# A change to a kernel

A Trainium2 kernel in raw Bass. Each change is traced through the code before it is run; then its result is given, and at the end why.

## The inputs

From the reference program:

~~~python
D_MODEL = 1024
BATCH = 1
SEQ = 2048
DEPTH = 1
DEC_BATCH = 8
DEC_SEQ = 4
PAST_LEN = 8192
PAGE_SIZE = 128
HEAD_DIM = 64
MIX_WIDTH = D_MODEL
N_HEADS_SB = (MIX_WIDTH // HEAD_DIM) // 2
N_HEADS_DIL = MIX_WIDTH // HEAD_DIM - N_HEADS_SB
W_SB = N_HEADS_SB * HEAD_DIM
W_DIL = N_HEADS_DIL * HEAD_DIM
DILATIONS = ((128, 1), (512, 4), (2048, 16))
W_MAX = max(w for w, _ in DILATIONS)
ROT_DIM = HEAD_DIM // 4
ROPE_THETA = 500000.0
Q_BLOCK = 128
PLE_DIM = 256
SB_BIAS_INIT = -8.0
EPS = 1e-6
kernel_name = "hymba_stickbreak_dilated_decoder_step"
_drawn_inputs = setup_inputs
def setup_inputs(seed: int = 0) -> dict:
    key = jax.random.key(seed)
    ks = jax.random.split(key, 24)
    f32 = jnp.float32
    n_pages = PAST_LEN // PAGE_SIZE
    n_used = DEC_BATCH * n_pages
    n_phys = n_used + max(1, n_used // 4)
    n_buf = min(W_MAX, PAST_LEN)
    nrm = lambda k, shp, sc=1.0: jax.random.normal(k, shp, f32) * sc
    page_table = jax.random.permutation(ks[0], n_phys)[:n_used].reshape(DEC_BATCH, n_pages).astype(jnp.int32)
    return {
        "x_prompt": nrm(ks[1], (BATCH, SEQ, D_MODEL)),
        "x_sample": nrm(ks[2], (DEC_BATCH, DEC_SEQ, D_MODEL)),
        "cache_k_sb": nrm(ks[3], (DEPTH, n_phys, PAGE_SIZE, N_HEADS_SB, HEAD_DIM)),
        "cache_v_sb": nrm(ks[4], (DEPTH, n_phys, PAGE_SIZE, N_HEADS_SB, HEAD_DIM)),
        "cache_k_win": nrm(ks[5], (DEPTH, DEC_BATCH, n_buf, N_HEADS_DIL, HEAD_DIM)),
        "cache_v_win": nrm(ks[6], (DEPTH, DEC_BATCH, n_buf, N_HEADS_DIL, HEAD_DIM)),
        "page_table": page_table,
        "p_prompt": nrm(ks[7], (DEPTH, BATCH, SEQ, PLE_DIM)),
        "p_sample": nrm(ks[8], (DEPTH, DEC_BATCH, DEC_SEQ, PLE_DIM)),
        "attn_norm": 1.0 + nrm(ks[9], (DEPTH, D_MODEL), 0.02),
        "w_in": nrm(ks[10], (DEPTH, D_MODEL, 4 * MIX_WIDTH), D_MODEL ** -0.5),
        "sb_bias": SB_BIAS_INIT + nrm(ks[18], (DEPTH, N_HEADS_SB), 0.1),
        "q_norm_dil": 1.0 + nrm(ks[11], (DEPTH, HEAD_DIM), 0.02),
        "k_norm_dil": 1.0 + nrm(ks[12], (DEPTH, HEAD_DIM), 0.02),
        "out_norm_sb": 1.0 + nrm(ks[13], (DEPTH, W_SB), 0.02),
        "out_norm_dil": 1.0 + nrm(ks[14], (DEPTH, W_DIL), 0.02),
        "w_out": nrm(ks[15], (DEPTH, MIX_WIDTH, D_MODEL), MIX_WIDTH ** -0.5),
        "w_ple": nrm(ks[16], (DEPTH, PLE_DIM, D_MODEL), PLE_DIM ** -0.5),
        "w_ple_gate": nrm(ks[17], (DEPTH, D_MODEL, D_MODEL), D_MODEL ** -0.5),
    }
def setup_inputs(seed=0):
    import zlib
    import numpy as np
    out = dict(_drawn_inputs(seed))
    spreads = {}
    factors = {'attn_norm': 2.82,
     'q_norm_dil': 8.0,
     'k_norm_dil': 3.121,
     'out_norm_sb': 8.0,
     'out_norm_dil': 8.0}
    for name, (base, spread) in spreads.items():
        noise = np.random.default_rng([zlib.crc32(name.encode()), seed]).standard_normal(out[name].shape)
        drawn = base * np.exp(spread * noise) if base else spread * noise
        out[name] = __import__('jax').numpy.asarray(drawn.astype(out[name].dtype))
    for name, factor in factors.items():
        out[name] = (out[name] * factor).astype(out[name].dtype)
    return out
~~~

## The kernel

This version passes the check below. Parts that the changes do not touch are left out, as marked.

~~~python
import math
import concourse.bass as bass
from concourse import mybir
from contextlib import ExitStack
F32 = mybir.dt.float32
F32R = mybir.dt.float32r
I32 = mybir.dt.int32
ALU = mybir.AluOpType
ACT = mybir.ActivationFunctionType
AX = mybir.AxisListType
P = 128
D = 1024
SEQ = 2048
DEC_B, DEC_S = 8, 4
NS = DEC_B * DEC_S
H, DH = 8, 64
W = H * DH
PAIRS = H // 2
# ... lines 19 to 22 left out
TILES = SEQ // P
KC = D // P
# ... lines 25 to 28 left out
class Mem:
# ... lines 30 to 40 left out
    def sem(self, name):
        self.used.append(self.nc.alloc_semaphore(name=f"{self.tag}_{name}"))
        return self.used[-1]
    def sems(self, name, n):
        return [self.sem(f"{name}{i}") for i in range(n)]
# ... lines 46 to 48 left out
        engine=mybir.EngineType.Activation, ins=[], outs=[]))
def flat(ap):
    n = len(ap.shape)
    if n == 5:
        return ap.rearrange("a b s h d -> (a b s) (h d)")
    return ap
def hold(eng, sem, value):
    eng.wait_ge(sem, value)
    if not isinstance(value, int):
        eng.sem_inc(TICK[0], 1)
TICK = [None]
def steps(eng, body):
    for item in (0, 1, 2):
        body(item, item % 2, item // 2)
    with eng.Fori(1, TILES // 2 - 1) as o:
        body(1 + 2 * o, 1, o)
        body(2 + 2 * o, 0, o + 1)
    for item in (TILES - 1, TILES):
        body(item, item % 2, item // 2)
def following(item, slot, use):
    return item + 1, 1 - slot, use + slot
def first(item):
# ... lines 71 to 83 stand in the diff
    C0 = half * GROUPS * W
    C1 = GROUPS * W
    QK_STEPS = 6
    ctx = ExitStack()
    with ctx:
# ... lines 89 to 103 left out
        else:
            x_in = m.sb("x_in", [P, 2, D])
            junk = m.sb("junk", [P, D])
            ident = m.sb("ident", [P, P])
            ps_T = m.ps("ps_T", [P, 2, 512])
        ps_G = m.ps("ps_G", [P, GROUPS, 512])
        w_loaded = m.sems("w_loaded", 4)
        w_hi_done = m.sem("w_hi_done")
        w_split = m.sem("w_split")
        consts = m.sem("consts")
        norm_loaded = m.sem("norm_loaded")
        mhalf_set = m.sem("mhalf_set")
        x_loaded = m.sems("x_loaded", 2)
        grp_done = m.sem("grp_done")
        evacuated = m.sem("evacuated")
        stored = [m.sems(f"stored{g}_", 2) for g in range(GROUPS)]
# ... lines 120 to 156 left out
        def loaded(eng, c):
            if c < AHEAD:
                eng.wait_ge(ahead_loaded[c], 16)
            else:
                eng.wait_ge(w_loaded[c % 4], 16 * ((c - AHEAD) // 4 + 1))
        def kept(item, slot):
            n = rows_of(item)
            by_chunk = "p (c r) -> p c r"
            hi, lo, scale = t["xT_hi"][bass.ts(item, P), :], t["xT_lo"][bass.ts(item, P), :], t["x_scale"][bass.ts(item, P), :]
# ... lines 166 to 170 left out
        def _(sp):
# ... lines 172 to 174 left out
            if not mixer_b:
                sp.dma_start(ident[:, :], t["ident"][:, :]).then_inc(consts, 16)
# ... lines 177 to 186 left out
            if mixer_b:
                for i, n in enumerate(("q_norm_dil", "k_norm_dil")):
                    sp.dma_start(g_qk[:, i, :], t[n][0:1, :].to_broadcast([P, DH])).then_inc(consts, 16)
                sp.dma_start(rope[:, :, :], t["rope"].rearrange("n p r -> p n r")).then_inc(consts, 16)
            def load(item, slot):
                n = rows_of(item)
                sp.dma_start(x_in[0:n, slot, :], x_p[bass.ts(item - 1, P), :]).then_inc(x_loaded[slot], 16)
            def body(item, slot, use):
# ... lines 195 to 201 stand in the diff
                                .then_inc(ahead_loaded[c], 16)
                if not last(item) and mixer_b:
# ... lines 204 to 233 left out
        def _(pool):
            nc.gpsimd.memset(mhalf[:, :], -0.5).then_inc(mhalf_set, 1)
            hold(pool, mhalf_set, 1)
            def rms(item, slot, use):
# ... lines 238 to 242 left out
                nc.gpsimd.tensor_scalar(stat[0:n, slot, 1:2], stat[0:n, slot, 0:1], 1.0 / D, EPS,
                                        ALU.mult, ALU.add).then_inc(mean_done, 1)
# ... lines 245 to 271 left out
        def _(dve):
            dve.wait_ge(norm_loaded, 16)
            def split(c):
                k, cols = c // 2, slice((c % 2) * D, (c % 2 + 1) * D)
# ... lines 276 to 279 left out
            def low_parts(item, slot, use):
# ... lines 281 to 283 left out
                for b in range(2):
                    dve.wait_ge(hi_done, 2 * item + b + 1)
                    src = ps_T[:, b, :].rearrange("p (c r) -> p c r", r=P)[:, :, 0:n]
# ... lines 287 to 331 left out
        def _(act):
            load_exp_ln_table(nc, act)
            act.wait_ge(norm_loaded, 16)
            def high_w(c):
                k, cols = c // 2, slice((c % 2) * D, (c % 2 + 1) * D)
# ... lines 337 to 339 left out
            def high_parts(item, slot, use):
# ... lines 341 to 346 left out
                for b in range(2):
                    act.wait_ge(x_turned, 2 * item + b + 1)
                    src = ps_T[:, b, :].rearrange("p (c r) -> p c r", r=P)[:, :, 0:n]
                    nc.scalar.activation(xT_hi[:, slot, 4 * b:4 * b + 4, 0:n], src, ACT.Copy).then_inc(hi_done, 1)
            def body(item, slot, use):
# ... lines 352 to 356 left out
                for g in range(GROUPS):
# ... lines 358 to 361 left out
                    nc.scalar.activation(out[0:n, slot, g * W:(g + 1) * W], ps_G[0:n, g, :], ACT.Copy,
                                         scale=stat[0:n, slot, r:r + 1]).then_inc(evacuated, 1)
# ... lines 364 to 380 left out
        def _(pe):
            def turn(item, slot, use):
# ... lines 383 to 392 left out
            def body(item, slot, use):
# ... lines 394 to 398 left out
                if first(item):
                    for k in range(KC):
                        pe.wait_ge(w_split, 2 * k + 2)
                        for g in range(GROUPS):
                            cols = slice(g * W, (g + 1) * W)
# ... lines 404 to 414 left out
                for g in range(GROUPS):
                    if not first(item):
                        pe.wait_ge(evacuated, GROUPS * item - GROUPS + g + 1)
                    for k in range(KC):
                        cols = slice(g * W, (g + 1) * W)
# ... lines 420 to 426 left out
                    if g == 1 and not last(item) and not mixer_b:
                        turn(*following(item, slot, use))
            if not mixer_b:
                pe.wait_ge(consts, 16)
                turn(0, 0, 0)
            steps(pe, body)
def stick_breaking_prompt(nc, t, held, pair_loaded, dil_qk_loaded):
    QT = 512 // P
    NQ = TILES // QT
    STEPS = []
    for Q in range(NQ):
        for s in range(QT * Q + QT):
# ... lines 439 to 445 stand in the diff
        return (g // NP,) + STEPS[g % NP]
    def first_col(g):
        p, Q, j, s = step(g)
        return max(0, j - QT * Q) * P
    def diagonal(g):
        p, Q, j, s = step(g)
        return j >= QT * Q
    def scaled_to(g):
# ... lines 454 to 480 stand in the diff
        ident = m.sb("ident", [P, P])
        ident_r = m.sb("ident_r", [P, P], F32R)
# ... lines 483 to 494 left out
        qk_in = held[:, :].rearrange("p (a n d) -> p a n d", a=2, d=P)
        v_all = m.sb("v_all", [P, TILES, W])
        T_hi = m.sb("T_hi", [P, 2, 2, SEQ], F32R)
        T_lo = m.sb("T_lo", [P, 2, 2, SEQ], F32R)
        el = m.sb("el", [P, 2, 2, 512])
        sp_ = m.sb("sp", [P, 2, 2, 512])
# ... lines 501 to 503 left out
        E = m.sb("E", [P, 3, 512])
        LE = m.sb("LE", [P, 2, 512])
        acc = m.sb("acc", [P, 2, 512])
        o_out = m.sb("o_out", [P, 2, TILES, P])
# ... lines 508 to 518 stand in the diff
        z_done = m.sem("z_done")
        exp_done = m.sem("exp_done")
        ln_done = m.sem("ln_done")
# ... lines 522 to 527 left out
        a_done = m.sem("a_done")
        av_done = m.sem("av_done")
        L_read = m.sem("L_read")
        acc_done = m.sem("acc_done")
# ... lines 532 to 553 stand in the diff
            else:
# ... lines 555 to 575 stand in the diff
                sp.dma_start(o_rows[:, tiles, (PAIRS - 1) * P:PAIRS * P],
                             o_out[:, (PAIRS - 1) % 2, tiles, :]).then_inc(o_stored, 16)
            sp.wait_ge(o_stored, 16 * (PAIRS - 1 + NQ))
        @block.gpsimd
        def _(pool):
            nc.gpsimd.memset(zeros[:, :], 0.0).then_inc(zeroed, 1)
            nc.gpsimd.memset(lift[:, :], 0.0).then_inc(zeroed, 1)
            pool.wait_ge(zeroed, 2)
            for r in range(0, P, 32):
                nc.gpsimd.memset(lift[r:r + 1, :], 1.0).then_inc(zeroed, 1)
            def high(g):
                c, b = first_col(g), g % 2
                for h in range(2):
                    pool.wait_ge(sp_done, 2 * g + h + 1)
# ... lines 590 to 602 stand in the diff
            dve.wait_ge(zeroed, 6)
            nc.vector.tensor_copy(lift_r[:, :], lift[:, :]).then_inc(set_up, 1)
            nc.vector.tensor_scalar(later_r[:, :], suffix[:, 0, :], -NEG, None, ALU.mult).then_inc(set_up, 1)
            dve.wait_ge(set_up, 5)
            nc.vector.tensor_tensor(bias_lo[:, :], bias[:, :], bias_hi[:, :].bitcast(F32), ALU.subtract).then_inc(set_up, 1)
            dve.wait_ge(set_up, 6)
            for h in range(2):
                for n, part in enumerate((bias_hi, bias_lo)):
                    r = slice(h * DH + 32 * n, h * DH + 32 * n + 32)
                    nc.vector.tensor_copy(bias_at[r, :], part[r, h:H:2].bitcast(F32)).then_inc(set_up, 1)
            dve.wait_ge(set_up, 10)
            for h in range(2):
                nc.vector.tensor_copy(all_r[:, h, (1 - h) * DH:(2 - h) * DH], zeros[:, 0:DH]).then_inc(set_up, 1)
# ... lines 616 to 626 stand in the diff
                    dve.wait_ge(ln_done, g + 1)
                if g >= 2:
                    dve.wait_ge(lo_done, 2 * g + h - 3)
                nc.vector.scalar_tensor_tensor(out=sp_[:, b, h, c:512], in0=Z[:, z(g), h, c:512], scalar=LINEAR,
                                               in1=el[:, b, h, c:512], op0=ALU.max, op1=ALU.min).then_inc(sp_done, 1)
            def low(g, h):
                c, b = first_col(g), g % 2
                dve.wait_ge(hi_done, 2 * g + h + 1)
                nc.vector.tensor_tensor(sp_lo[:, b, h, c:512], sp_[:, b, h, c:512],
                                        sp_hi[:, b, h, c:512].bitcast(F32), ALU.subtract).then_inc(lo_done, 1)
            def scale(g):
                p, Q, j, s = step(g)
                c, c0 = first_col(g), 512 if s == 0 else first_col(g - 1)
                dve.wait_ge(av_done, g + 1)
                if s == 0 and NQ * p + Q >= 2:
                    dve.wait_ge(o_turned, NQ * p + Q - 1)
                if c < c0:
                    op = nc.vector.tensor_copy(acc[:, Q % 2, c:c0], L[:, c:c0])
                if c0 < 512:
                    dve.wait_ge(E_done, scaled_to(g))
                    op = nc.vector.tensor_tensor(LE[:, g % 2, c0:512], L[:, c0:512], E[:, g % 3, c0:512], ALU.mult)
                op.then_inc(L_read, 1)
            def add(g):
                p, Q, j, s = step(g)
                if s > 0:
                    c0 = first_col(g - 1)
                    dve.wait_ge(L_read, g + 1)
                    if scaled_to(g) > 1:
# ... lines 655 to 692 stand in the diff
                if g >= 2:
                    act.wait_ge(sp_done, 2 * g - 2)
                nc.scalar.activation(el[:, g % 2, :, c:512], Z[:, z(g), :, c:512], ACT.Exp).then_inc(exp_done, 1)
            def ln(g):
                c = first_col(g)
                act.wait_ge(exp_done, g + 1)
                nc.scalar.activation(el[:, g % 2, :, c:512], el[:, g % 2, :, c:512], ACT.Ln, bias=1.0).then_inc(ln_done, 1)
            def weights(g):
                c = first_col(g)
                act.wait_ge(sum_done, 2 * g + 2)
                if g >= 2:
                    act.wait_ge(av_done, g - 1)
                nc.scalar.activation(a[:, g % 2, :, c:512], Z[:, z(g), :, c:512], ACT.Exp).then_inc(a_done, 1)
            def left(g):
                c0 = first_col(g - 1)
                act.wait_ge(total_done, totals_to(g - 1))
# ... lines 709 to 750 stand in the diff
                    nc.tensor.matmul(Z[:, z(g), h, c:512], lift_r[r, :], bias_row[r, p, c:512], start=True, stop=False,
                                     skip_group_check=True)
                if diagonal(g):
                    for h in range(2):
                        nc.tensor.matmul(Z[:, z(g), h, c:c + P], ident_r[:, :], later_r[:, :], start=False, stop=False,
                                         skip_group_check=True)
                for n, (kt, qt) in enumerate(((T_hi, T_hi), (T_lo, T_hi), (T_hi, T_lo))):
                    for h in range(2):
                        r = slice(h * DH, (h + 1) * DH)
                        mm = nc.tensor.matmul(Z[:, z(g), h, c:512], kt[r, p % 2, 1, keys], qt[r, p % 2, 0, qs],
                                              start=False, stop=(n == 2), skip_group_check=True)
                        if n == 2:
                            mm.then_inc(z_done, 1)
            def sums(g):
                c, b = first_col(g), g % 2
                for h in range(2):
                    pe.wait_ge(hi_done, 2 * g + h + 1)
                    nc.tensor.matmul(Z[:, z(g), h, c:512], suf_r[:, :], sp_hi[:, b, h, c:512], start=False,
                                     stop=False, skip_group_check=True)
                for h in range(2):
                    pe.wait_ge(lo_done, 2 * g + h + 1)
                    nc.tensor.matmul(Z[:, z(g), h, c:512], suf_r[:, :], sp_lo[:, b, h, c:512], start=False,
                                          stop=True, skip_group_check=True).then_inc(sum_done, 1)
            def totals(g):
                c, b, (p, Q, j, s) = first_col(g), g % 2, step(g)
                if j == 0:
                    return
                if scaled_to(g) > 0:
                    pe.wait_ge(E_done, scaled_to(g))
                for n, part in enumerate((sp_hi, sp_lo)):
                    for h in range(2):
                        mm = nc.tensor.matmul(total[:, c:512], all_r[:, h, :], part[:, b, h, c:512],
                                              start=(s == 0 and n == 0 and h == 0), stop=(j == 1 and n == 1 and h == 1),
                                              skip_group_check=True)
                mm.then_inc(total_done, 1)
            def weigh(g):
                c, (p, Q, j, s) = first_col(g), step(g)
                if p == 0 and s == 0 and Q < 2:
                    pe.wait_ge(v_loaded[Q], 16)
                pe.wait_ge(a_done, g + 1)
                if g > 0:
                    pe.wait_ge(L_read, g)
                for h in range(2):
# ... lines 794 to 817 stand in the diff
        sp.dma_start(view[:, i, :, :], src.rearrange("(n p) c -> p n c", p=P)[:, :, p * P:(p + 1) * P]).then_inc(loaded, 16)
def paged_constants(held):
    C, views, at = H * DEC_S, {}, 0
    for name, rows, shape in (("ident", P, (P,)), ("own", P, (W,)), ("pick", P, (DEC_S,)), ("newer", P, (P,)),
# ... lines 822 to 824 left out
        view = held[0:rows, at:at + size]
        views[name] = view.rearrange("p (a b) -> p a b", a=shape[0]) if len(shape) == 2 else view
        at += size
    return views
def load_paged_constants(sp, t, held, loaded):
    v = paged_constants(held)
    sp.dma_start(v["qk_new"][:, 0, :], t["q_sb_s"]).then_inc(loaded, 16)
    sp.dma_start(v["qk_new"][:, 1, :], flat(t["k_sb_s"])).then_inc(loaded, 16)
    sp.dma_start(v["v_new"], flat(t["v_sb_s"])).then_inc(loaded, 16)
    for name, src in (("ident", "ident"), ("own", "own_head4"), ("pick", "pick4"), ("newer", "newer"), ("every", "every"),
                      ("spread", "spread"), ("fresh", "fresh")):
        sp.dma_start(v[name], t[src]).then_inc(loaded, 16)
    for c in range(P // DEC_S):
        h = c % H
        sp.dma_start(v["bias"][c * DEC_S:(c + 1) * DEC_S, :], t["sb_bias"][0:1, h:h + 1].to_broadcast([DEC_S, 1])) \
            .then_inc(loaded, 16)
def dilated_prompt(nc, t, held, dil_qk_loaded, paged_loaded):
    DILS = (1, 4, 16)
# ... lines 843 to 847 left out
    NI = len(ITEMS)
    G = NI * PAIRS
    FILLS = 8
    CLOSES = [br == 2 or x % 4 == 2 for br, x in ITEMS]
    GROUPS = sum(CLOSES)
# ... lines 853 to 880 left out
    with ctx:
        m = Mem(nc, ctx, "dil")
        ident = m.sb("ident", [P, P])
# ... lines 884 to 888 left out
        T_hi = m.sb("T_hi", [P, 2, 2, SEQ], F32R)
        T_lo = m.sb("T_lo", [P, 2, 2, SEQ], F32R)
# ... lines 891 to 896 left out
        o_out = m.sb("o_out", [P, 2, TILES, P])
        Z = m.ps("Z", [P, 4, 512])
        ps_T = m.ps("ps_T", [P, 2, 512])
        O = m.ps("O", [P, 512])
        OB = m.ps("OB", [P, 512])
        ident_loaded = m.sem("ident_loaded")
        masks_loaded = m.sem("masks_loaded")
        consts_r = m.sem("consts_r")
        v_loaded = m.sems("v_loaded", 2)
        qk_odd_loaded = m.sem("qk_odd_loaded")
        turned = m.sem("turned")
        turn_hi = m.sem("turn_hi")
        turn_lo = m.sem("turn_lo")
# ... lines 910 to 917 left out
        o_turned = m.sem("o_turned")
# ... lines 919 to 928 left out
        def _(sp):
            sp.dma_start(ident[:, :], t["ident"][:, :]).then_inc(ident_loaded, 16)
            def load_v(b):
                p, br = b // NB, b % NB
                cols, runs = slice(p * P, (p + 1) * P), TILES // DILS[br]
# ... lines 934 to 951 left out
        def _(pool):
            def store(b):
                p, br = b // NB, b % NB
                cols, runs = slice(p * P, (p + 1) * P), TILES // DILS[br]
# ... lines 956 to 971 left out
        def _(dve):
# ... lines 973 to 976 left out
            def low(p, f, src):
                dve.wait_ge(turn_hi, FILLS * p + f + 1)
                cols = slice((f % 4) * 512, (f % 4 + 1) * 512)
# ... lines 980 to 1005 left out
            def put_out(g):
                p, br, x = item(g)
                b, x4 = branch(g), x - x % 4
                dve.wait_ge(o_turned, group(g) + 1)
                dve.wait_ge(inv_done, group(g) + 1)
                if x4 == 0 and b >= 2:
                    dve.wait_ge(stored[b % 2], 2 * 16 * dmas_to(b - 2))
                nc.vector.tensor_tensor(o_out[:, b % 2, x4:x4 + 4, :].rearrange("p n (h d) -> p (n h) d", d=DH),
                                        OB[:, :].rearrange("p (n d) -> p n d", d=DH),
                                        inv[:, group(g) % 2, :, :].rearrange("p n h -> p (n h)").unsqueeze(2)
                                        .to_broadcast([P, 8, DH]), ALU.mult).then_inc(o_scaled, 1)
                if ends(g):
                    dve.wait_ge(ln_done, b + 1)
                    nc.vector.tensor_tensor(lse[:, b % 2, :, :], lse[:, b % 2, :, :], keep[:, b % 2, 0, :, :],
                                            ALU.subtract).then_inc(lse_done, 1)
# ... lines 1021 to 1035 left out
        def _(act):
            load_exp_ln_table(nc, act)
            def high(p, f, src):
                act.wait_ge(turned, FILLS * p + f + 1)
                nc.scalar.activation(T_hi[:, p % 2, f // 4, (f % 4) * 512:(f % 4 + 1) * 512], src, ACT.Copy).then_inc(turn_hi, 1)
# ... lines 1041 to 1045 left out
            def weights(g):
                p, br, x = item(g)
                b, nt = branch(g), count(g)
                w = 512 // nt
                for h in range(2):
                    act.wait_ge(max_done, 2 * g + h + 1)
                    if g >= 2:
                        act.wait_ge(pt_done[h], g - 1)
                    for n in range(nt):
                        cols = slice(n * w, (n + 1) * w)
                        e = nc.scalar.activation(sc[:, g % 2, h, cols], Z[:, 2 * (g % 2) + h, cols], ACT.Exp,
                                                 bias=keep[:, b % 2, 0, x + n, h:h + 1],
                                                 accum_out=keep[:, b % 2, 1, x + n, h:h + 1])
                    e.then_inc(exp_done, 1)
# ... lines 1060 to 1134 left out
            def turn_out(g):
                pe.wait_ge(oT_copied, group(g) + 1)
                for n in range(4):
                    tr = nc.tensor.transpose(OB[:, n * P:(n + 1) * P], oT[:, n * P:(n + 1) * P], ident[:, :])
                tr.then_inc(o_turned, 1)
# ... lines 1140 to 1168 left out
def stick_breaking_sample(nc, t, held, paged_loaded):
    C = H * DEC_S
    NC = 4
    GP = 4
# ... lines 1173 to 1176 left out
    RING = 2 * NC
    LANES = PAGE // GP
    GROUPS = PAGES // GP
    TB = 4
    ctx = ExitStack()
    with ctx:
        m = Mem(nc, ctx, "sbs")
        views = paged_constants(held)
        ident, own, pick, newer, every, spread, bias, fresh, qk_new, v_new = (
            views[n] for n in ("ident", "own", "pick", "newer", "every", "spread", "bias", "fresh", "qk_new", "v_new"))
        every_table = m.sb("every_table", [P, DEC_B * PAGES], I32)
        page_f = m.sb("page_f", [P, DEC_B * GROUPS])
        rows = m.sb("rows", [P, DEC_B * GROUPS], I32)
# ... lines 1190 to 1203 left out
        sp_ = m.sb("sp", [P, CK])
        S = m.sb("S", [P, CK])
# ... lines 1206 to 1212 left out
        Z = m.ps("Z", [P, 512])
        AT = m.ps("AT", [P, 512])
# ... lines 1215 to 1227 left out
        k_loaded = m.sems("k_loaded", RING)
        v_loaded = m.sems("v_loaded", RING)
# ... lines 1230 to 1242 left out
        a_done = m.sem("a_done")
# ... lines 1244 to 1419 left out
            def weights(n):
                act.wait_ge(arg_done, n + 1)
                nc.scalar.activation(a[:, :], a[:, :], ACT.Exp).then_inc(a_done, 1)
# ... lines 1423 to 1500 left out
            def weigh(n):
                b, s = n // NSB, n % NSB
                for j in range(NC):
                    q = NC * n + j
                    pe.wait_ge(v_loaded[q % RING], 16 * (q // RING + 1))
                pe.wait_ge(aT_copied, n + 1)
                if s == 0:
                    if b > 0:
                        pe.wait_ge(o_masked, b)
                    nc.tensor.matmul(O[0:C, :], aT_new[:, b, :], v_new[:, :], start=True, stop=False)
                for i in range(GP):
                    for j in range(NC):
                        mm = nc.tensor.matmul(O[j * C:(j + 1) * C, :], aT[:, i, j * C:(j + 1) * C], v_ring[:, (NC * n + j) % RING, i, :],
                                              start=(s == 0 and i == 0 and j > 0), stop=(s == NSB - 1 and i == GP - 1))
                mm.then_inc(av_done, 1)
# ... lines 1516 to 1553 left out
def dilated_sample(nc, t):
    C = H * DEC_S
    E = 4
    STEPS = DEC_B // E
    NA = 512 // P
# ... lines 1559 to 1561 left out
    with ctx:
        m = Mem(nc, ctx, "dls")
        ident = m.sb("ident", [P, P])
# ... lines 1565 to 1584 left out
        F = m.ps("F", [P, 512])
        O = m.ps("O", [P, 512])
        R = m.ps("R", [P, 512])
        consts = m.sem("consts")
# ... lines 1589 to 1593 left out
        k_loaded = m.sems("k_loaded", E)
        v_loaded = m.sems("v_loaded", 2)
        v_new_loaded = m.sem("v_new_loaded")
        turned = m.sem("turned")
# ... lines 1598 to 1676 left out
            def weights(st):
                dve.wait_ge(consts, 16 * 4)
                dve.wait_ge(scored, 2 * st + 2)
                if st > 0:
                    dve.wait_ge(p_turned, st)
                nc.vector.tensor_tensor(s[:, 0:1024], Sc[:, :, :].rearrange("p a c -> p (a c)"), mask[:, 0:1024], ALU.add)
                nc.vector.tensor_tensor(s[:, 1024:KEYS], F[:, 0:DEC_S], mask[:, 1024:KEYS], ALU.add).then_inc(masked, 1)
                dve.wait_ge(masked, st + 1)
                nc.vector.tensor_reduce(stat[:, st, 0:1], s[:, :], AX.X, ALU.max, negate=True).then_inc(max_done, 1)
                dve.wait_ge(exp_done, st + 1)
                nc.vector.tensor_tensor(s[:, :], s[:, :], count[:, :], ALU.mult).then_inc(counted, 1)
                dve.wait_ge(counted, st + 1)
                nc.vector.tensor_reduce(stat[:, st, 1:2], s[:, :], AX.X, ALU.add).then_inc(summed, 1)
                dve.wait_ge(summed, st + 1)
                nc.vector.reciprocal(stat[:, st, 2:3], stat[:, st, 1:2]).then_inc(inv_done, 1)
                dve.wait_ge(p_turned, st + 1)
                nc.vector.tensor_copy(pT[:, NA:NT, :], ps_T[:, 1, :].rearrange("p (n c) -> p n c", c=P)).then_inc(p_copied[1], 1)
# ... lines 1694 to 1795 left out
def merge(nc, t):
    PC = PLE // P
    N = TILES + 1
    ctx = ExitStack()
    with ctx:
# ... lines 1801 to 1821 left out
        ident = m.sb("ident", [P, P])
        T = m.ps("T", [P, 2, 512])
# ... lines 1824 to 1826 left out
        consts = m.sem("consts")
# ... lines 1828 to 2097 left out
            def high(i, hi, hi_done, turned):
                n = rows_of(i)
                for b in range(2):
                    act.wait_ge(turned, 2 * i + b + 1)
                    src = T[:, b, :].rearrange("p (c r) -> p c r", r=P)[:, :, 0:n]
                    nc.scalar.activation(hi[:, 4 * b:4 * b + 4, 0:n], src, ACT.Copy).then_inc(hi_done, 1)
# ... lines 2104 to 2235 left out
def build(nc, t):
# ... lines 2237 to 2243 left out
    with nc.semaphore("tick") as tick:
        TICK[0] = tick
        ahead_loaded = [nc.alloc_semaphore(name=f"ahead_loaded{c}") for c in range(4)]
        pair_loaded = [nc.alloc_semaphore(name=f"pair_loaded{x}") for x in range(4)]
        dil_qk_loaded = nc.alloc_semaphore(name="dil_qk_loaded")
        paged_loaded = nc.alloc_semaphore(name="paged_loaded")
        with nc.sbuf_tensor("held", [P, 2 * TILES * P], F32) as held:
# ... lines 2251 to 2279 left out
    before = np.where(k >= q, 0.0, NEG)
# ... lines 2281 to 2301 left out
    entry, new_tok = np.arange(NS)[None, None, :] // DEC_S, np.arange(NS)[None, None, :] % DEC_S
# ... lines 2303 to 2323 left out
~~~

## The check

Each version is built for the chip and then run in the instruction-level simulator with its race detector on. The run must end, and the outputs must be finite and agree with the reference within bounds. A version can fail by a data race, a semaphore race, a deadlock, NaN or inf, wrong values, a read of memory that it has not written, or a refusal by the build. The simulator fills memory that was never written with NaN and refuses most reads of bytes that still belong to an earlier tile.

## Change 1, to the kernel above

~~~diff
--- before.py
+++ after.py
@@ -71,13 +71,12 @@
     return isinstance(item, int) and item == 0
 def last(item):
     return isinstance(item, int) and item == TILES
-def load_prompt_pair(sp, t, held, p, loaded):
+def load_prompt_quarter(sp, t, held, p, Q, loaded):
     qk_in = held[:, :].rearrange("p (a n d) -> p a n d", a=2, d=P)
-    rows = [r.rearrange("(n p) c -> p n c", p=P) for r in (t["q_sb"], flat(t["k_sb_p"]))]
-    for n in range(2):
-        tiles = slice(n * TILES // 2, (n + 1) * TILES // 2)
-        for i in range(2):
-            sp.dma_start(qk_in[:, i, tiles, :], rows[i][:, tiles, p * P:(p + 1) * P]).then_inc(loaded[2 * i + n], 16)
+    tiles = slice(Q * TILES // 4, (Q + 1) * TILES // 4)
+    for i, src in enumerate((t["q_sb"], flat(t["k_sb_p"]))):
+        rows = src.rearrange("(n p) c -> p n c", p=P)
+        sp.dma_start(qk_in[:, i, tiles, :], rows[:, tiles, p * P:(p + 1) * P]).then_inc(loaded[Q], 16)
 def project(nc, t, half, held, ahead_loaded, pair_loaded):
     mixer_b = half == 1
     GROUPS = 4
@@ -195,7 +194,8 @@
                 n = rows_of(item)
                 if isinstance(item, int) and item == TILES - 1:
                     if mixer_b:
-                        load_prompt_pair(sp, t, held, 0, pair_loaded)
+                        for Q in range(4):
+                            load_prompt_quarter(sp, t, held, 0, Q, pair_loaded)
                     else:
                         for c in range(4):
                             sp.dma_start(next_rows[:, c, :], w_rows[:, c // 2, C1 + (c % 2) * D:C1 + (c % 2 + 1) * D]) \
@@ -439,7 +439,9 @@
             STEPS.append((Q, QT * Q + QT - 1 - s, s))
     NP = len(STEPS)
     G = NP * PAIRS
-    FILLS = 4
+    NALL = NQ * PAIRS
+    EARLY = 2
+    PIECES = 3
     ZS = 3
     LINEAR = 30.0
     def step(g):
@@ -454,27 +456,29 @@
         return g + 1 - NQ * (g // NP) - sum(x[2] == 0 for x in STEPS[:g % NP + 1])
     def totals_to(g):
         return g + 1 - NQ * (g // NP) - sum(x[1] == 0 for x in STEPS[:g % NP + 1])
-    def closing(p, Q):
-        return NP * p + max(n for n, x in enumerate(STEPS) if x[0] == Q)
-    FILL_AT = {}
-    for p in range(PAIRS):
-        for f in range(FILLS):
-            FILL_AT.setdefault(0 if p == 0 else NP * (p - 1) + 8 * (f + 1), []).append(("fill", p, f))
-    TURN_AT = {closing(p, Q) + 5: ("turn", p, Q) for p in range(PAIRS) for Q in range(NQ)}
-    SLOTS = []
-    for g in range(G):
-        SLOTS += FILL_AT.get(g, [])
-        if g in TURN_AT:
-            SLOTS.append(TURN_AT[g])
-        SLOTS.append(("step", g, None))
-    K = len(SLOTS)
-    SLOTS.append(("turn", PAIRS - 1, NQ - 1))
-    SLOT = {x: n % ZS for n, x in enumerate(SLOTS)}
-    TAKEN_FROM = {x: SLOTS[n - ZS] for n, x in enumerate(SLOTS) if n >= ZS}
+    def quarter(g):
+        return NQ * step(g)[0] + step(g)[1]
+    def closing(n):
+        return NP * (n // NQ) + max(i for i, x in enumerate(STEPS) if x[0] == n % NQ)
     def z(g):
-        return SLOT["step", g, None]
-    def entry(k):
-        return SLOTS[k] if 0 <= k < K else (None, None, None)
+        return g % ZS
+    def fills_to(n):
+        return min(n, EARLY) if n <= EARLY else EARLY + PIECES * (n - EARLY)
+    def fill_at(g):
+        p, Q, j, s = step(g)
+        n = quarter(g) + EARLY
+        if s >= PIECES or n >= NALL:
+            return None
+        t0 = QT * (n % NQ)
+        a, b = ((0, 1), (1, 3), (3, 4))[s]
+        return fills_to(n) + s, n // NQ, t0 + a, t0 + b
+    def fill_cols(g):
+        c = first_col(g)
+        p, piece_p, a, b = fill_at(g)
+        return slice(c - (b - a) * P, c)
+    def turn_at(g):
+        n = quarter(g) - EARLY
+        return n if step(g)[3] == 0 and n >= 0 else None
     ctx = ExitStack()
     with ctx:
         m = Mem(nc, ctx, "sbp")
@@ -508,11 +512,11 @@
         Z = m.ps("Z", [P, ZS, 2, 512])
         total = m.ps("total", [P, 512])
         L = m.ps("L", [P, 512])
+        ident_loaded = m.sem("ident_loaded")
         consts = m.sem("consts")
         zeroed = m.sem("zeroed")
         set_up = m.sem("set_up")
         v_loaded = m.sems("v_loaded", 2)
-        q_loaded, k_loaded = pair_loaded[0:2], pair_loaded[2:4]
         turned = m.sem("turned")
         turn_hi = m.sem("turn_hi")
         turn_lo = m.sem("turn_lo")
@@ -532,22 +536,15 @@
         o_turned = m.sem("o_turned")
         o_copied = m.sem("o_copied")
         o_stored = m.sem("o_stored")
-        q_rows = t["q_sb"].rearrange("(n p) c -> p n c", p=P)
-        k_rows = flat(t["k_sb_p"]).rearrange("(n p) c -> p n c", p=P)
         v_rows = flat(t["v_sb_p"]).rearrange("(n p) c -> p n c", p=P)
         o_rows = t["o_sb"].rearrange("(n p) c -> p n c", p=P)
         block = ctx.enter_context(nc.Block())
-        def wait_free(eng, entry):
-            last_use = TAKEN_FROM.get(entry)
-            if last_use is None:
+        def wait_free(eng, g):
+            if g < ZS:
+                if g > 0:
+                    eng.wait_ge(turn_lo, g)
                 return
-            kind, x, y = last_use
-            if kind == "step":
-                eng.wait_ge(a_done, x + 1)
-            elif kind == "fill":
-                eng.wait_ge(turn_lo, FILLS * x + y + 1)
-            else:
-                eng.wait_ge(o_copied, NQ * x + y + 1)
+            eng.wait_ge(a_done, g - ZS + 1)
         def wait_split_read(eng, g):
             if step(g)[2] == 0:
                 eng.wait_ge(sum_done, 2 * g + 2)
@@ -555,21 +552,23 @@
                 eng.wait_ge(total_done, totals_to(g))
         @block.sync
         def _(sp):
-            sp.dma_start(ident[:, :], t["ident"][:, :]).then_inc(consts, 16)
+            sp.dma_start(ident[:, :], t["ident"][:, :]).then_inc(ident_loaded, 16)
             sp.dma_start(suffix[:, :, :], t["suffix"].rearrange("a p c -> p a c")).then_inc(consts, 16)
             sp.dma_start(bias[:, :], t["sb_bias"][0:1, :].to_broadcast([P, H])).then_inc(consts, 16)
-            for p in range(PAIRS):
-                if p > 0:
-                    sp.wait_ge(turned, FILLS * p)
-                    load_prompt_pair(sp, t, held, p, pair_loaded)
-                if p == 0:
-                    for n, tiles in enumerate((slice(0, QT), slice(QT, TILES))):
-                        sp.dma_start(v_all[:, tiles, :], v_rows[:, tiles, :]).then_inc(v_loaded[n], 16)
-                else:
-                    sp.wait_ge(o_copied, NQ * p)
-                    sp.dma_start(o_rows[:, :, (p - 1) * P:p * P], o_out[:, (p - 1) % 2, :, :]).then_inc(o_stored, 16)
-            sp.wait_ge(turned, FILLS * PAIRS)
-            load_dilated_qk(sp, t, held, 0, dil_qk_loaded)
+            for n, tiles in enumerate((slice(0, QT), slice(QT, TILES))):
+                sp.dma_start(v_all[:, tiles, :], v_rows[:, tiles, :]).then_inc(v_loaded[n], 16)
+            for n in range(NALL):
+                if n + NQ < NALL:
+                    sp.wait_ge(turned, fills_to(n + 1))
+                    load_prompt_quarter(sp, t, held, (n + NQ) // NQ, n % NQ, pair_loaded)
+                if n + NQ == NALL:
+                    sp.wait_ge(turned, fills_to(NALL))
+                    load_dilated_qk(sp, t, held, 0, dil_qk_loaded)
+                done = n - 2 * EARLY
+                if done >= 0 and done % NQ == NQ - 1:
+                    p = done // NQ
+                    sp.wait_ge(o_copied, done + 1)
+                    sp.dma_start(o_rows[:, :, p * P:(p + 1) * P], o_out[:, p % 2, :, :]).then_inc(o_stored, 16)
             for Q in range(NQ):
                 sp.wait_ge(o_copied, NQ * (PAIRS - 1) + Q + 1)
                 tiles = slice(QT * Q, QT * Q + QT)
@@ -590,13 +589,12 @@
                     if g >= 2:
                         wait_split_read(pool, g - 2)
                     nc.gpsimd.tensor_copy(sp_hi[:, b, h, c:512], sp_[:, b, h, c:512]).then_inc(hi_done, 1)
-            for k in range(-2, K):
-                kind, g, _ = entry(k + 2)
-                if kind == "step":
-                    high(g)
+            for g in range(G):
+                high(g)
         @block.vector
         def _(dve):
-            dve.wait_ge(consts, 48)
+            dve.wait_ge(consts, 32)
+            dve.wait_ge(ident_loaded, 16)
             nc.vector.tensor_copy(suf_r[:, :], suffix[:, 0, :]).then_inc(set_up, 1)
             nc.vector.tensor_copy(bias_hi[:, :], bias[:, :]).then_inc(set_up, 1)
             nc.vector.tensor_copy(ident_r[:, :], ident[:, :]).then_inc(set_up, 1)
@@ -616,11 +614,17 @@
                 nc.vector.tensor_copy(all_r[:, h, h * DH:(h + 1) * DH], suffix[:, 1, 0:DH]).then_inc(set_up, 1)
             for p in range(PAIRS):
                 nc.vector.tensor_scalar(bias_row[:, p, :], zeros[:, :], bias_at[:, p:p + 1], None, ALU.add).then_inc(set_up, 1)
-            def fill(p, f):
-                dve.wait_ge(turn_hi, FILLS * p + f + 1)
-                cols = slice(f % 2 * 1024, f % 2 * 1024 + 1024)
-                nc.vector.tensor_tensor(T_lo[:, p % 2, f // 2, cols], Z[:, SLOT["fill", p, f], :, :].rearrange("p a b -> p (a b)"),
-                                        T_hi[:, p % 2, f // 2, cols].bitcast(F32), ALU.subtract).then_inc(turn_lo, 1)
+            def first_fill(n):
+                dve.wait_ge(turn_hi, n + 1)
+                cols = slice(n * 512, (n + 1) * 512)
+                nc.vector.tensor_tensor(T_lo[:, 0, :, cols], Z[:, n + 1, :, :], T_hi[:, 0, :, cols].bitcast(F32),
+                                        ALU.subtract).then_inc(turn_lo, 1)
+            def fill(g):
+                e, p, a, b = fill_at(g)
+                dve.wait_ge(turn_hi, e + 1)
+                cols = slice(a * P, b * P)
+                nc.vector.tensor_tensor(T_lo[:, p % 2, :, cols], Z[:, z(g), :, fill_cols(g)],
+                                        T_hi[:, p % 2, :, cols].bitcast(F32), ALU.subtract).then_inc(turn_lo, 1)
             def softplus(g, h):
                 c, b = first_col(g), g % 2
                 if h == 0:
@@ -655,38 +659,41 @@
                         dve.wait_ge(acc_done, scaled_to(g) - 1)
                     nc.vector.tensor_tensor(acc[:, Q % 2, c0:512], acc[:, Q % 2, c0:512], LE[:, g % 2, c0:512],
                                             ALU.add).then_inc(acc_done, 1)
-            for k in range(-2, K):
-                (kind, g, _), (new, x, y) = entry(k), entry(k + 2)
-                weighed = g - 1 if kind == "step" and g > 0 else None
-                if new == "fill":
-                    fill(x, y)
-                if new == "step":
+            for n in range(EARLY):
+                first_fill(n)
+            for k in range(-2, G):
+                x = k + 2
+                if x < G:
                     softplus(x, 0)
                     softplus(x, 1)
-                if weighed is not None:
-                    scale(weighed)
-                if new == "step":
+                    if fill_at(x) is not None:
+                        fill(x)
+                if k > 0:
+                    scale(k - 1)
+                if x < G:
                     low(x, 0)
                     low(x, 1)
-                if weighed is not None:
-                    add(weighed)
+                if k > 0:
+                    add(k - 1)
             scale(G - 1)
             add(G - 1)
         @block.scalar
         def _(act):
             load_exp_ln_table(nc, act)
-            def fill(p, f):
-                act.wait_ge(turned, FILLS * p + f + 1)
-                cols = slice(f % 2 * 1024, f % 2 * 1024 + 1024)
-                nc.scalar.activation(T_hi[:, p % 2, f // 2, cols], Z[:, SLOT["fill", p, f], :, :].rearrange("p a b -> p (a b)"),
-                                     ACT.Copy).then_inc(turn_hi, 1)
-            def put_out(p, Q):
-                act.wait_ge(o_turned, NQ * p + Q + 1)
+            def first_fill(n):
+                act.wait_ge(turned, n + 1)
+                nc.scalar.activation(T_hi[:, 0, :, n * 512:(n + 1) * 512], Z[:, n + 1, :, :], ACT.Copy).then_inc(turn_hi, 1)
+            def fill(g):
+                e, p, a, b = fill_at(g)
+                act.wait_ge(turned, e + 1)
+                nc.scalar.activation(T_hi[:, p % 2, :, a * P:b * P], Z[:, z(g), :, fill_cols(g)], ACT.Copy).then_inc(turn_hi, 1)
+            def put_out(n, slot):
+                p, Q = n // NQ, n % NQ
+                act.wait_ge(o_turned, n + 1)
                 if Q == 0 and p > 1:
                     act.wait_ge(o_stored, 16 * (p - 1))
-                nc.scalar.activation(o_out[:, p % 2, QT * Q:QT * Q + QT, :],
-                                     Z[:, SLOT["turn", p, Q], 0, :].rearrange("p (n d) -> p n d", d=P),
-                                     ACT.Copy).then_inc(o_copied, 1)
+                nc.scalar.activation(o_out[:, p % 2, QT * Q:QT * Q + QT, :].rearrange("p (b n) d -> p b (n d)", b=2),
+                                     Z[:, slot, :, 0:2 * P], ACT.Copy).then_inc(o_copied, 1)
             def exp(g):
                 c = first_col(g)
                 act.wait_ge(z_done, 2 * g + 2)
@@ -709,42 +716,57 @@
                 if g >= 3:
                     act.wait_ge(L_read, g - 2)
                 nc.scalar.activation(E[:, g % 3, c0:512], total[:, c0:512], ACT.Exp).then_inc(E_done, 1)
-            for k in range(-2, K):
-                (kind, g, _), (new, x, y) = entry(k), entry(k + 2)
-                if new == "fill":
-                    fill(x, y)
-                if new == "turn":
-                    put_out(x, y)
-                if new == "step":
+            for n in range(EARLY):
+                first_fill(n)
+            for k in range(-2, G):
+                x = k + 2
+                if x < G:
                     exp(x)
-                if kind == "step":
-                    weights(g)
-                if new == "step":
+                    if turn_at(x) is not None:
+                        put_out(turn_at(x), z(x))
+                    if fill_at(x) is not None:
+                        fill(x)
+                if k >= 0:
+                    weights(k)
+                if x < G:
                     ln(x)
-                if kind == "step" and g + 1 < G and step(g + 1)[3] > 0:
-                    left(g + 1)
-            put_out(PAIRS - 1, NQ - 1)
+                if 0 <= k < G - 1 and step(k + 1)[3] > 0:
+                    left(k + 1)
+                if x == G:
+                    put_out(NALL - 2, z(G))
+            put_out(NALL - 1, z(G + 1))
         @block.tensor
         def _(pe):
-            def fill(p, f):
-                wait_free(pe, ("fill", p, f))
-                pe.wait_ge((q_loaded if f < 2 else k_loaded)[f % 2], 16 * p + 16)
-                for n in range(8):
-                    tr = nc.tensor.transpose(Z[:, SLOT["fill", p, f], n // 4, n % 4 * P:n % 4 * P + P],
-                                             qk_in[:, f // 2, 8 * (f % 2) + n, :], ident[:, :])
+            def first_fill(n):
+                pe.wait_ge(pair_loaded[n], 32)
+                for i in range(2):
+                    for x in range(QT):
+                        tr = nc.tensor.transpose(Z[:, n + 1, i, x * P:(x + 1) * P], qk_in[:, i, QT * n + x, :], ident[:, :])
                 tr.then_inc(turned, 1)
-            def turn_out(p, Q):
-                wait_free(pe, ("turn", p, Q))
-                pe.wait_ge(acc_done, scaled_to(closing(p, Q)))
-                for n in range(QT):
-                    tr = nc.tensor.transpose(Z[:, SLOT["turn", p, Q], 0, n * P:(n + 1) * P], acc[:, Q % 2, n * P:(n + 1) * P],
-                                             ident[:, :])
+            def fill(g):
+                e, p, a, b = fill_at(g)
+                pe.wait_ge(pair_loaded[a // QT], 32 * (p + 1))
+                at = fill_cols(g).start
+                for i in range(2):
+                    for x in range(a, b):
+                        c = at + (x - a) * P
+                        tr = nc.tensor.transpose(Z[:, z(g), i, c:c + P], qk_in[:, i, x, :], ident[:, :])
+                tr.then_inc(turned, 1)
+            def turn_out(n, slot):
+                pe.wait_ge(acc_done, scaled_to(closing(n)))
+                for x in range(QT):
+                    tr = nc.tensor.transpose(Z[:, slot, x // 2, x % 2 * P:(x % 2 + 1) * P],
+                                             acc[:, n % 2, x * P:(x + 1) * P], ident[:, :])
                 tr.then_inc(o_turned, 1)
             def score(g):
                 c, (p, Q, j, s) = first_col(g), step(g)
-                wait_free(pe, ("step", g, None))
-                if g % NP == 0:
-                    pe.wait_ge(turn_lo, FILLS * p + FILLS)
+                wait_free(pe, g)
+                if turn_at(g) is not None:
+                    turn_out(turn_at(g), z(g))
+                if fill_at(g) is not None:
+                    fill(g)
+                if s == 0:
+                    pe.wait_ge(turn_lo, fills_to(quarter(g) + 1))
                 keys, qs = slice(j * P, (j + 1) * P), slice(Q * 512 + c, Q * 512 + 512)
                 for h in range(2):
                     r = slice(h * DH, (h + 1) * DH)
@@ -794,24 +816,25 @@
                     mm = nc.tensor.matmul(L[h * DH:(h + 1) * DH, c:512], v_all[:, j, p * P + h * DH:p * P + (h + 1) * DH],
                                           a[:, g % 2, h, c:512], start=True, stop=True, skip_group_check=True)
                 mm.then_inc(av_done, 1)
-            pe.wait_ge(consts, 48)
-            for k in range(-2, K):
-                (kind, g, _), (new, x, y) = entry(k), entry(k + 2)
-                if new == "fill":
-                    fill(x, y)
-                if new == "turn":
-                    turn_out(x, y)
-                if new == "step":
-                    if x == 0:
-                        pe.wait_ge(set_up, 14 + PAIRS)
+            pe.wait_ge(ident_loaded, 16)
+            for n in range(EARLY):
+                first_fill(n)
+            pe.wait_ge(set_up, 14 + PAIRS)
+            for k in range(-2, G):
+                x = k + 2
+                if x < G:
                     score(x)
-                if kind == "step":
-                    sums(g)
-                    totals(g)
-                    if g > 0:
-                        weigh(g - 1)
+                elif x == G:
+                    wait_free(pe, G)
+                    turn_out(NALL - 2, z(G))
+                if k >= 0:
+                    sums(k)
+                    totals(k)
+                    if k > 0:
+                        weigh(k - 1)
             weigh(G - 1)
-            turn_out(PAIRS - 1, NQ - 1)
+            wait_free(pe, G + 1)
+            turn_out(NALL - 1, z(G + 1))
 def load_dilated_qk(sp, t, buf, p, loaded):
     view = buf[:, :].rearrange("p (a n d) -> p a n d", a=2, d=P)
     for i, src in enumerate((t["q_dl"], flat(t["k_win_p"]))):
~~~

### Trace

1. Hunks in order.
- The `load_prompt_pair` helper becomes `load_prompt_quarter`: two DMAs into `held` per quarter, each adding 16 to `loaded[Q]`.
- `project` calls it for four quarters of pair 0.
- Constants: `FILLS` goes; `NALL`, `EARLY=2`, `PIECES=3` come.
- The slot tables become `z(g)=g%3`, `fills_to`, `fill_at`, `fill_cols`, `turn_at`. Fills and output turns now share the PSUM slot of a step.
- `ident_loaded` is new, and `q_loaded`/`k_loaded` go.
- `wait_free` and the SP loop are rewritten, and the Pool loop is plain.
- DVE, ACT and PE get new fills, new turns and new loops.

2. Numbers. STEPS has 4+8+12+16=40 entries, so NP=40, G=160, NALL=16. `fills_to`: 0, 1, 2, 5, 8, ... and `fills_to(16)`=44. Real fills are 2 early ones plus 3 in each of quarters 0..13, so 44. The counts agree.

3. Do the columns inside a slot overlap? At s=0, c=384: the fill takes 256:384, the turn takes 0:256 in both banks, the score 384:512. At s=1, c=256: the fill of tiles 1..2 takes 0:256. At s=2, c=128: the fill takes 0:128. All are disjoint, and every quarter has at least 4 steps. `T_hi[..., a*P:b*P]` has widths 128, 256, 128, matching `fill_cols`.

4. Does the score's `start=True` destroy transposed data? The Trainium skill's PSUM page says it clears has_written bits over the bank and written quadrants, not data. Score follows turn and fill in that bank, and its later matmuls and `sums` use `c:512`, whose bits its first matmul has set. No transpose enters the slot between score and `sums`. The values survive.

5. Slot reuse. The first fills sit in slots 1 and 2. `score(1)` waits turn_lo 1 and `score(2)` waits turn_lo 2, through `if g > 0: eng.wait_ge(turn_lo, g)`. From g=3, a_done g-2 means `weights(g-3)` is over. That needed sum_done, hence lo_done, and `low(x)` stands behind DVE `fill(x)`. ACT's put_out and fill come before its weights. So all readers have finished; for g=3 this gives a_done 1.

6. Are T_hi and T_lo ready? Quarter 0 waits turn_lo 1, quarter 1 waits 2, quarter 2 (g=12) waits 5, fed by steps 0..2 with e=2,3,4. Quarter 15 waits 44, fed in quarter 13. Pair p's first fill falls in pair p-1's Q=2, after every score of pair p-2. ACT waits `turned`, which PE posts later than those reads, and matmuls complete in program order. The overwrite is ordered.

7. Loads. SP n=0 waits turned 1, then reloads quarter 0 for pair 1; n=11 waits 32. `fill` waits `pair_loaded[a // QT]` for 32(p+1), the full count of both DMAs for every pair so far, and the next pair on that semaphore is issued only after PE has consumed the last. At n=12, turned 44 guards the dilated overwrite. A partial count cannot pass.

8. Stores. n=7, 11, 15 store pairs 0, 1, 2 after o_copied 4, 8, 12; the last four bring o_stored to 7·16, as waited. `put_out(8)` in quarter 10 needs o_stored 16. SP reached that store after turned 20 and o_copied 4, both produced by quarter 5. `put_out(12)` in quarter 14 needs 32, enabled in quarter 9. There is no cycle. The 16-step reuse of o_stored has the same trigger points as the removed code: pair p-1 is stored on `o_copied >= 4p`, and ACT waits 16(p-1). SP's own waits do not order store 0's landing before store 1's issue; the change adds no new overlap there.

9. Turns. `turn_out(n)` waits acc_done for `closing(n)`. The closest case has a four-step quarter between: closing is x-5, whose weigh is at PE iteration x-4, while `score(x)` is at x-2. DVE `scale` at s=0 waits o_turned q-1, and for q=n+2 that is n+1. acc is safe. Last trips: at k=158 a_done 158 frees slot 1 (step 157) for quarter 14; then a_done 159 frees slot 2 (step 158) for quarter 15. ACT puts out 14 after `weights(158)`, so nothing blocks. The rearranged o_out view is [128,2,256], the same as Z's; tile x sits in bank x//2 at column x%2·128.

10. Bank sharing, ACT against PE: ACT put_out and fill follow `exp(x)`, which waits for z_done of both heads, and precede `ln(x)`. DVE `softplus` follows ln_done, so PE `sums(x)` comes after ACT's reads.

11. Bank sharing, DVE against PE: DVE `fill(x)` reads both banks after `softplus(x,1)`, yet `sums(x)` for h=0 waits only `hi_done`, fed by softplus h=0. From x=3, `weigh(x-2)` has waited L_read x-2, posted by `scale(x-3)`, which follows `fill(x)` in DVE's FIFO; that orders it. For x=0, 1, 2 no such wait exists: `weigh(0)` skips L_read.

12. How close is that? The bytes are disjoint (x=0: DVE 256:384, PE 384:512), so no byte race exists; only simultaneous bank access would count. After z_done of step 0, ACT does exp, fill and ln over 256 elements each, and DVE two softplus halves and the fill, about 2.3 µs in all. Meanwhile PE must pass `score(1)` and `score(2)`, with fp32 transposes and 16 products of 256 or 384 columns plus diagonals, probably longer. `sums(1)` stands behind a_done 1, and `sums(2)` behind a_done 2, well after their DVE fills. An overlap in time looks unlikely, though no semaphore forbids it.

13. Constants. DVE waits consts 32 (suffix, bias) and ident_loaded 16. PE waits ident_loaded before its transposes and set_up before scoring. DVE's first fills come after setup, which needs nothing from PE, so startup proceeds.

14. Weighing. Counts, slots, columns and the last trips agree. The riskiest access is DVE's fill read beside `sums` in steps 0..2: disjoint in bytes and separated by PE's two queued scores, and from step 3 closed by `pe.wait_ge(L_read, g)`. A pass is the forecast, with a bank conflict as the main alternative.

Verdict before the run: it passes the check (chance of passing: 68 in 100).

### Result

The version failed with a data race.

~~~text
PsumBankConflict: PSUM bank conflict (core 0): PE WRITE(sbp_Z) and the earlier DVE READ(sbp_Z) both use PSUM bank 0, partitions 0-31, and nothing orders them: the earlier instruction is DVE instruction #260 and engine PE is only synchronized with DVE instructions through #258.
Prior Instruction I-4124 : DVE TensorTensor wait:S[sbp_turn_hi]>=3 out=[dt.float32r@sbp_T_lo_set+1024:[[8192, 128], [2048, 2], [1, 128]]] in=[dt.float32@sbp_Z_set+256:[[3072, 128], [512, 2], [1, 128]], dt.float32@sbp_T_hi_set+1024:[[8192, 128], [2048, 2], [1, 128]]] op=AluOpType.subtract  update:S[sbp_turn_lo]++1
Current Instruction I-8495 :  PE Matmult wait:S[sbp_hi_done]>=1 out=[dt.float32@sbp_Z_set+384:[[3072, 128], [1, 128]]] in=[dt.float32r@sbp_sp_hi_set+384:[[2048, 128], [1, 128]], dt.float32r@sbp_suf_r_set:[[128, 128], [1, 128]]] start_tensor_calc=False stop_tensor_calc=False tile_size=(128, 128) tile_position=(0, 0) 
~~~

## Trying a fix

Step 11 found this: DVE #260, waiting `turn_hi` 3, is `fill(0)`; the PE Matmult waiting `hi_done` 1 is `sums(0)`, h=0. Bank 0 is shared, and disjoint bytes do not excuse it. A repair can make `sums(g)` wait for that step's `turn_lo`, steps 1 and 2 included.

~~~diff
--- before.py
+++ after.py
@@ -786,4 +786,6 @@
             def sums(g):
                 c, b = first_col(g), g % 2
+                if fill_at(g) is not None:
+                    pe.wait_ge(turn_lo, fill_at(g)[0] + 1)
                 for h in range(2):
                     pe.wait_ge(hi_done, 2 * g + h + 1)
~~~

For step 0 the wait is `turn_lo` 3, exactly what DVE #260 completes; steps 1 and 2 wait 4 and 5. No cycle arises: `fill(g)` needs only `score(g)` and ACT's copy, and DVE already runs it before `low(g)`, on which `sums(g)` depends. No space or increment is added. The remaining risk is a later fault hidden by this early stop, such as two stores counted together in `o_stored`, though the removed code counted them alike. Chance of passing: 85 in 100.

The patched version failed with a semaphore race.

~~~text
SemaphoreRace: Activation (I-8113) waits for semaphore $135 sbp_o_stored >= 32, which can be met by SP (I-3110) (incremented it to 32) and also by SP (I-3115) (incremented it to 48): on hardware the wait may pass after either.
~~~

### A second try, on top of the first

The first fault is gone; another that it hid now shows. `put_out(12)`, with p=3, waits `o_stored` 32 to reuse the buffer of store 1. I-3110 is store 1, counted to 32, and I-3115 is store 2, counted to 48. SP issues store 2 on `o_copied` 12, posted before that wait, and nothing says that store 1 has landed. The removed code likely escaped this: the pair 3 load was issued after store 1, and its strongly ordered completion reached ACT through the fills. Now the last quarter load, at n=11, precedes store 1, and quarter 14 fills nothing. Step 8 missed that lost link. A repair must issue each store only after the earlier counts are complete. Waiting in SP serves every pair and leaves ACT's counts and the final total alone.

~~~diff
--- before.py
+++ after.py
@@ -569,4 +569,6 @@
                     p = done // NQ
                     sp.wait_ge(o_copied, done + 1)
+                    if p > 0:
+                        sp.wait_ge(o_stored, 16 * p)
                     sp.dma_start(o_rows[:, :, p * P:(p + 1) * P], o_out[:, p % 2, :, :]).then_inc(o_stored, 16)
             for Q in range(NQ):
~~~

Store 1 now follows a full 16 and store 2 a full 32, so store 2's increment comes after those that `put_out(12)` counts, and store 1's after the 16 of `put_out(8)`. When SP waits, it has issued only the counted stores, so its own waits are unambiguous and cannot block for ever. The four last stores are read only by the final full count. A fault in the last turns or after this block could still be hidden; that looks unlikely. Chance of passing: 90 in 100.

The patched version passed the check.

The run confirms that both messages are gone; it was not run on a chip. The patch cures both faults. From step 3 on the `turn_lo` wait repeats the order of `L_read`, and the run tested no narrower form. The `o_stored` wait gives up overlap: stores 1 and 2 are no longer issued while earlier ones are in flight, and the dilated loads stand behind it. The second try's "A repair must issue each store only after the earlier counts are complete" is too strict: issuing store 2 only after `put_out(12)` has passed its wait, or giving the stores separate semaphores, would also remove the ambiguity. The printed code shows no third place to mend.

## Why change 1 failed

The deciding rule for the bank is the one in the first message, and the Trainium skill's PSUM page agrees: guard PSUM by bank and quadrant, not by address. Before the change, PE scored only after every fill of the pair had posted `turn_lo`, and a fill had a slot of its own.

The same page says simultaneous accesses raise `PSUM_COLLISION` and can corrupt the read, even in disjoint columns. A chip is therefore exposed to real harm. Whether the two overlap in time there is not run.

The second fault rests on the DMA page's rule: a DMA's increments come from up to 16 engines that finish independently, so with two DMAs in flight on one semaphore a count can be met before the earlier one has landed. On one engine the strongly ordered increment follows every earlier write, but nothing orders different engines.

The trace in hindsight. Step 11 found the exact pair: "`sums(x)` for h=0 waits only `hi_done`" and, for x=0, 1, 2, "no such wait exists". Its ordering argument from x=3 on holds.

The error is step 12. It set estimated durations ("probably longer") against a missing semaphore and concluded "An overlap in time looks unlikely". Step 14 then forecast a pass, although the race detector asks only whether anything orders the two accesses.

Step 8 holds a second error. It saw that SP's waits do not order one store's landing before the next one's issue, then compared trigger points and closed with "the change adds no new overlap". The second run refutes that. Equal trigger points were not enough: what had to be compared is what SP issues between a store and ACT's wait, and who waits for it. `put_out(8)` is still covered, since the quarter load at n=8 follows store 0 and the fill in quarter 10 waits for it. No such load stands behind store 1 for `put_out(12)`. The patched version supplies the order directly.

To carry over. When a change puts a second kind of data into a PSUM bank that another engine also uses, find the semaphore chain between each access to that data and the other engines' accesses to the same bank and quadrant, reads included, in the first trips too. Disjoint columns and estimated durations do not replace that chain. When a change moves loads among stores that share a semaphore, check also which completion kept each partial wait safe, up to the last trip, where the loads run out.
